# Two-layer transformer forward pass with mixed attention, PEER layer and MLP

A Trainium2 kernel in raw Bass, and a series of changes to it. Each change is traced through the code, then its result is given.

SP streams each weight block through a ring of four `raw` slots; ScalarE rounds a slot into `w_hi`, the Vector engine subtracts to get `w_lo`, and PE multiplies both with split activations, raising `chunk_used` once per chunk. Between the projections, PE, ScalarE and the Vector engine pipeline the attention heads over the eight PSUM banks, with semaphores such as `scored`, `exp_made` and `head_out` handing over each head. In the PEER section the Vector engine and Pool build one-hot operands in 32 batches per half, PE sums them into gates, and ScalarE copies them to `gates_w`. Nested `ExitStack` groups place attention and PEER buffers over `x_hi`, `x_lo`, `a_hi` and `a_lo`, so semaphore waits must keep the tenants of those bytes apart.

## The inputs

The reference program's inputs, by name, type and shape:

~~~text
x: float32 [1, 256, 2048]
attn_norm_gain: float32 [1, 2048]
w_in: float32 [1, 2048, 6160]
forget_bias: float32 [1, 16]
fox_out_gain: float32 [1, 1024]
dil_out_gain: float32 [1, 1024]
w_out: float32 [1, 2048, 2048]
ffn_norm_gain: float32 [1, 2048]
peer_query: float32 [1, 2048, 2048]
peer_sub_keys: float32 [1, 8, 2, 128, 128]
peer_down: float32 [1, 16384, 2048]
peer_up: float32 [1, 16384, 2048]
final_norm_gain: float32 [2048]
norm_mix_2: float32 [1, 2048]
w_in_2: float32 [1, 2048, 5136]
swa_sinks_2: float32 [1, 12]
rel_bias_2: float32 [32, 12]
gla_gate_w_2: float32 [1, 16, 384]
gla_gate_b_2: float32 [1, 384]
gla_norm_2: float32 [1, 192]
swa_out_norm_2: float32 [1, 768]
sb_out_norm_2: float32 [1, 512]
w_out_2: float32 [1, 2048, 2048]
norm_mlp_2: float32 [1, 2048]
w_mlp_in_2: float32 [1, 2048, 8192]
w_mlp_out_2: float32 [1, 8192, 2048]
norm_final_2: float32 [2048]
~~~

## The kernel

This version passes the check below. Parts that the changes do not touch are left out, as marked.

~~~python
from contextlib import ExitStack
import numpy as np
import concourse.bass as bass
from concourse import mybir
ALU = mybir.AluOpType
ACT = mybir.ActivationFunctionType
F32 = mybir.dt.float32
F32R = mybir.dt.float32r
BF16 = mybir.dt.bfloat16
U32 = mybir.dt.uint32
AX = mybir.AxisListType.X
P = 128
S = 256
NT = S // P
D = 2048
KT = D // P
HD = 64
EPS = 1e-6
NEG = -1e30
SUB = 8
RING = 4
WIDE = 512
IN1 = 6160
FQ, FK, FV, FG, DQ, DK, DV = 0, 1024, 2048, 3072, 3088, 4112, 5136
FOX_H = DIL_H = 16
IN2 = 5136
AQ, AK, AV, BQ, BK, BV, BR, BL, CQ, CK, CV = 0, 768, 1024, 1280, 1664, 2048, 2816, 3584, 3600, 4112, 4624
SWA_H, SWA_G = 12, 3
GLA_H, GLA_K, GLA_V, GLA_R = 4, 96, 192, 16
SB_H = 8
PH, TOPK, NKEY = 8, 16, 128
HALF_J = 64
N1, NB1 = 440, 14
N2, NB2 = 428, 12
PEER_ROUNDS, MLP_ROUNDS = 8, 4
C_IDENT, C_IOTA = 0, 128
K_UTRI, K_ONES, K_SUF, K_GTRI, K_GBLK, K_COS, K_SIN, K_HALF, K_MASK, K_COUNT, K_STRICT = (
    0, 128, 256, 384, 512, 640, 656, 672, 674, 1058, 1442)
K_COLS = 1570
TW = 383
def fixed_constants():
    out = np.zeros((P, 256), np.float32)
    out[:, C_IDENT:C_IDENT + P] = np.eye(P)
    out[:, C_IOTA:C_IOTA + P] = np.arange(P)
    return out
# ... lines 46 to 83 left out
def build(nc, a, out):
    ctx = ExitStack()
    with ctx:
        def sb(name, shape, dt=F32, stack=ctx):
            return stack.enter_context(nc.sbuf_tensor(name, shape, dt))
        def sem(name):
            return ctx.enter_context(nc.semaphore(name))
# ... lines 91 to 121 left out
        gates_w = big[:, 0:S * HALF_J]
        hid = big[:, 17184:18208].rearrange("p (t n) -> p t n", t=NT)
        with ExitStack() as part:
            x_hi = sb("x_hi", [P, KT, S], F32R, part)
            x_lo = sb("x_lo", [P, KT, S], F32R, part)
            a_hi = sb("a_hi", [P, KT, S], F32R, part)
            a_lo = sb("a_lo", [P, KT, S], F32R, part)
        with ExitStack() as part:
            sb("beside", [P, 2 * KT * S], F32, part)
            one1 = sb("one1", [P, 4, 8, P], F32, part)
            is2 = sb("is2", [P, 4, 8, HALF_J], F32, part)
            one2 = sb("one2", [P, 4, 8, HALF_J], F32, part)
        with ExitStack() as part:
            qkT = sb("qkT", [HD, 2, 2 * S], F32, part)
            prob = sb("prob", [P, 2, 3 * P], F32, part)
            probT = sb("probT", [P, 2, 3 * P], F32, part)
            hs = sb("hs", [P, 4, 5, 2], F32, part)
            fg = sb("fg", [P, 4, 2, 16], F32, part)
            cumT = sb("cumT", [16, 2, S], F32, part)
            rope = sb("rope", [P, 4, 32, 8], F32, part)
            biased = sb("biased", [P, 2, 3 * P], F32, part)
            g_log = sb("g_log", [P, NT, 384], F32, part)
            g_tmp = sb("g_tmp", [P, 384], F32, part)
            q_dec = sb("q_dec", [P, NT, 384], F32, part)
            k_inv = sb("k_inv", [P, NT, 384], F32, part)
        with ExitStack() as part:
            sb("beside_x", [P, 2 * KT * S], F32, part)
            kc = sb("kc", [P, K_COLS], F32, part)
            mask_b = sb("mask_b", [P, 3 * P], BF16, part)
            fbias = sb("fbias", [P, 16], F32, part)
            sinks = sb("sinks", [P, SWA_H], F32, part)
            buck = sb("buck", [33, TW + 1], F32, part)
            rel = sb("rel", [33, SWA_H], F32, part)
            relrow = sb("relrow", [SWA_H, TW + 1], F32, part)
            gw = sb("gw", [33, 384], F32, part)
            blT = sb("blT", [33, S], F32, part)
            k_end = sb("k_end", [P, NT, 2, 384], F32, part)
            with ExitStack() as swa:
                bias_t = sb("bias_t", [P, SWA_H, S], F32, swa)
            g_dec = sb("g_dec", [GLA_K, 4], F32, part)
            qdT = sb("qdT", [GLA_K, 4, P], F32, part)
            state = sb("state", [GLA_K, 4, GLA_V], F32, part)
            g_sc = sb("g_sc", [P, P], F32, part)
            sbw = sb("sbw", [P, 4, 3 * P], F32, part)
        with ExitStack() as part:
            sb("beside_qk", [P, 1024], F32, part)
            sbz = sb("sbz", [P, 4, 3 * P], F32, part)
# ... lines 169 to 171 left out
        ps = ctx.enter_context(nc.psum_tensor("ps", [P, 8, 512], F32))
        ps_flat = ps[:].rearrange("p b n -> p (b n)")
        rel_rows = nc.dram_tensor("rel_rows", (SWA_H, P, TW + 1), F32, kind="Internal").ap()
        hid_rows = nc.dram_tensor("hid_rows", (4 * PEER_ROUNDS, P, NT * WIDE), F32, kind="Internal").ap()
        ident = fix[:, C_IDENT:C_IDENT + P]
        iota = fix[:, C_IOTA:C_IOTA + P]
        def KC(at, n=P):
            return kc[:, at:at + n]
# ... lines 180 to 186 left out
        gain_loaded, small_loaded, stats_set = sem("gain_loaded"), sem("small_loaded"), sem("stats_set")
        rows_stored, bias_loaded = sem("rows_stored"), sem("bias_loaded")
        squared, var_made, rooted, normed = sem("squared"), sem("var_made"), sem("rooted"), sem("normed")
        x_turned, x_hi_made, x_lo_made = sem("x_turned"), sem("x_hi_made"), sem("x_lo_made")
        qk_turned, qk_copied, scored = sem("qk_turned"), sem("qk_copied"), sem("scored")
        max_made, exp_made, counted = sem("max_made"), sem("exp_made"), sem("counted")
        p_turned, p_copied, pv_made, head_out = sem("p_turned"), sem("p_copied"), sem("pv_made"), sem("head_out")
        gate_abs, gate_soft, gate_log = sem("gate_abs"), sem("gate_soft"), sem("gate_log")
        cum_made, cum_copied, roped = sem("cum_made"), sem("cum_copied"), sem("roped")
        act_step, dve_step, pool_step = sem("act_step"), sem("dve_step"), sem("pool_step")
        masks_made, rel_ready, rel_made, row_copied = sem("masks_made"), sem("rel_ready"), sem("rel_made"), sem("row_copied")
        pq_turned, pq_copied, sc_made, sc_copied = sem("pq_turned"), sem("pq_copied"), sem("sc_made"), sem("sc_copied")
        gate_diff, gate_exp, chosen_made = sem("gate_diff"), sem("gate_exp"), sem("chosen_made")
        ch_turned, ch_copied = sem("ch_turned"), sem("ch_copied")
        one1_made, is2_made, one2_made, g_summed, g_copied = sem("one1_made"), sem("is2_made"), sem("one2_made"), sem("g_summed"), sem("g_copied")
        bl_turned, bl_copied, gpre_made = sem("bl_turned"), sem("bl_copied"), sem("gpre_made")
        gla_abs, gla_soft, gla_log = sem("gla_abs"), sem("gla_soft"), sem("gla_log")
        gla_sum, gla_exp, gla_ops = sem("gla_sum"), sem("gla_exp"), sem("gla_ops")
        gla_dec, gla_decexp = sem("gla_dec"), sem("gla_decexp")
# ... lines 206 to 221 left out
        def after(name):
            b, x, y, nb = sections[name]
            kind = {"in1": (1, 0), "query": (1, 0), "in2": (1, 0), "out1": (0, 1), "out2": (0, 1)}.get(name, (.5, .5))
            return b + nb, x + int(nb * kind[0]), y + int(nb * kind[1])
        def bank(parity, t):
            return 2 * parity + t
# ... lines 228 to 237 left out
        GATES_AT = {0: 74, 1: 4}
        def batches_at(half, pos):
            return [m for m in range(32) if GATES_AT[half] + 3 * m // 2 == pos]
        def static(v):
            return isinstance(v, int)
# ... lines 243 to 250 left out
            def load(B, c, src):
                q = SUB * B + c
                if not static(q) or q >= RING:
                    sp.wait_ge(lo_made, q - RING + 1)
                n = src.shape[1] * src.shape[2]
                sp.dma_start(raw[:, c % RING, 0:n], src.rearrange("p k n -> p (k n)")).then_inc(raw_loaded[c % RING], 16)
            def gemm(name, w):
                b0, _, _, nb = sections[name]
                def blk(b, parity):
                    for c in range(SUB):
                        load(b0 + b, c, w[b, c])
                over_blocks(sp, nb, blk)
            def rounds(name, first_round, count, w_in, w_out):
                b0 = sections[name][0]
                def one(r):
                    for i in range(8):
                        for c in range(SUB):
                            w = w_in if i < 4 else w_out
                            load(b0 + 8 * r + i, c, w[4 * (first_round + r) + i % 4, c])
                one(0)
                with sp.Fori(1, count) as r:
                    one(r)
# ... lines 273 to 276 left out
            def phase(up, nd, nu):
                for i in range(4):
                    for c in range(SUB):
                        w = a["peer_up"][4 * nu + i, c] if up else a["peer_down"][4 * nd + i, c]
                        load(b0 + 4 * (nd + nu) + i, c, w)
# ... lines 282 to 299 left out
        def _(pool):
            steps = [0]
            def step(ins):
                steps[0] += 1
                ins.then_inc(pool_step, 1)
                pool.wait_ge(pool_step, steps[0])
            def spread(dst, row):
                return pool.dma_start(dst, row.partition_broadcast(P))
            pool.dma_start(fix[:], a["fix"]).then_inc(fix_loaded, 16)
            pool.dma_start(h[:], a["x"][0].rearrange("(t p) d -> p t d", p=P)).then_inc(x_loaded, 16)
            spread(gain, a["attn_norm_gain"][0]).then_inc(gain_loaded, 16)
            pool.dma_start(kc[:], a["kc"]).then_inc(kc_loaded, 16)
            spread(fbias[:], a["forget_bias"][0]).then_inc(small_loaded, 16)
            pool.wait_ge(normed, NT * 1)
            spread(gain[:, 0:1024], a["fox_out_gain"][0]).then_inc(gain_loaded, 16)
            spread(gain[:, 1024:2048], a["dil_out_gain"][0]).then_inc(gain_loaded, 16)
            pool.wait_ge(normed, NT * 2)
            spread(gain, a["ffn_norm_gain"][0]).then_inc(gain_loaded, 16)
            pool.wait_ge(chunk_used, SUB * after("query")[0])
            pool.dma_start(skT, a["peer_sub_keys"]).then_inc(small_loaded, 16)
            for half in range(2):
                base = 32 * half
                def batch(n, slot, half=half, base=base):
                    pool.wait_ge(is2_made, base + n + 1)
                    at = bass.ds(8 * n, 8)
                    nc.gpsimd.tensor_tensor(
                        one2[:, slot], is2[:, slot],
                        chosenT[:, 2, at].unsqueeze(2).to_broadcast([P, 8, HALF_J]), ALU.mult).then_inc(one2_made, 1)
                with pool.Fori(0, 8) as i:
                    for slot in range(4):
                        batch(4 * i + slot, slot)
            pool.wait_ge(added_out, after("peer")[2])
            spread(gain, a["final_norm_gain"]).then_inc(gain_loaded, 16)
            pool.wait_ge(normed, NT * 4)
            spread(gain, a["norm_mix_2"][0]).then_inc(gain_loaded, 16)
            step(nc.gpsimd.memset(gw[:], 0.0))
            step(nc.gpsimd.memset(blT[:], 0.0))
            step(nc.gpsimd.memset(blT[32:33, :], 1.0))
            nc.gpsimd.memset(rel[32:33, :], 1.0).then_inc(rel_ready, 1)
            pool.dma_start(kc[:], a["kc"]).then_inc(kc_loaded, 16)
            pool.dma_start(rel[0:32, :], a["rel_bias_2"]).then_inc(small_loaded, 16)
            pool.dma_start(buck[:], a["buck"]).then_inc(small_loaded, 16)
            pool.dma_start(gw[0:GLA_R, :], a["gla_gate_w_2"][0]).then_inc(small_loaded, 16)
            pool.dma_start(gw[32:33, :], a["gla_gate_b_2"]).then_inc(small_loaded, 16)
            spread(sinks[:], a["swa_sinks_2"][0]).then_inc(small_loaded, 16)
            pool.wait_ge(row_copied, 1)
            for p in range(4):
                pool.dma_start(rel_rows[:, 32 * p:32 * p + 32, :],
                               relrow[:].unsqueeze(1).to_broadcast([SWA_H, 32, TW + 1])).then_inc(rows_stored, 16)
            pool.wait_ge(rows_stored, 64)
            sheared = rel_rows.rearrange("h q x -> h (q x)")[:, 127:127 + P * TW]
            sheared = sheared.rearrange("h (q x) -> q h x", x=TW)[:, :, 0:S]
            pool.dma_start(bias_t[:], sheared).then_inc(bias_loaded, 16)
            pool.wait_ge(normed, NT * 5)
            spread(gain[:, 0:768], a["swa_out_norm_2"][0]).then_inc(gain_loaded, 16)
            for i in range(GLA_H):
                spread(gain[:, 768 + GLA_V * i:768 + GLA_V * (i + 1)], a["gla_norm_2"][0]).then_inc(gain_loaded, 16)
            spread(gain[:, 1536:2048], a["sb_out_norm_2"][0]).then_inc(gain_loaded, 16)
            pool.wait_ge(normed, NT * 6)
            spread(gain, a["norm_mlp_2"][0]).then_inc(gain_loaded, 16)
            pool.wait_ge(normed, NT * 7)
            spread(last_gain, a["norm_final_2"]).then_inc(gain_loaded, 16)
        def split_hi(act, B, c, n):
            q = SUB * B + c
            act.wait_ge(raw_loaded[c % RING], 16 * (2 * B + c // RING + 1))
            if not static(q) or q >= RING:
                act.wait_ge(chunk_used, q - RING + 1)
            act.activation(w_hi[:, c % RING, 0:2 * n], raw[:, c % RING, 0:2 * n], ACT.Copy).then_inc(hi_made, 1)
        def split_lo(dve, B, c, n):
            q = SUB * B + c
            dve.wait_ge(hi_made, q + 1)
            nc.vector.tensor_tensor(w_lo[:, c % RING, 0:2 * n], raw[:, c % RING, 0:2 * n],
                                    w_hi[:, c % RING, 0:2 * n].bitcast(F32), ALU.subtract).then_inc(lo_made, 1)
        @block.scalar
        def _(act):
            steps = [0]
            def step(ins):
                steps[0] += 1
                ins.then_inc(act_step, 1)
                act.wait_ge(act_step, steps[0])
            def norm(k):
# ... lines 381 to 383 left out
                if k in (1,):
                    act.wait_ge(head_out, FOX_H + DIL_H)
                if k in (2, 3, 6, 7):
                    act.wait_ge(added_out, after({2: "out1", 3: "peer", 6: "out2", 7: "mlp"}[k])[2])
                if k == 4:
                    act.wait_ge(normed, NT * 4)
                if k == 5:
                    act.wait_ge(head_out, FOX_H + DIL_H + SWA_H + SB_H)
                    act.wait_ge(go_copied, GLA_H * NT)
                last = None
# ... lines 394 to 400 left out
            def turn_hi(k):
                for g in range(8):
                    act.wait_ge(x_turned, 8 * k + g + 1)
                    act.activation(x_hi[:, 2 * g:2 * g + 2, :].rearrange("p k s -> p (k s)"), ps[:, 4 + g % 2, :],
                                   ACT.Copy).then_inc(x_hi_made, 1)
            def drain(B, parity, n, dst):
                act.wait_ge(chunk_used, SUB * (B + 1))
                for t in range(NT):
                    last = act.activation(dst(t), ps[:, bank(parity, t), 0:n], ACT.Copy)
                last.then_inc(copied_out, 1)
            def gemm(name, n, dst):
                b0, _, _, nb = sections[name]
                def place(b):
                    return lambda t: dst[:, t, bass.ds(b * n, n)]
                def blk(b, parity):
                    for c in range(SUB):
                        if c == 3 and dst is not None and not (static(b) and b == 0):
                            drain(b0 + b - 1, 1 - parity, n, place(b - 1))
                        split_hi(act, b0 + b, c, n)
# ... lines 420 to 422 left out
            def rounds(name, h0, count, func):
                b0 = sections[name][0]
                def one(r):
                    for i in range(8):
                        B = b0 + 8 * r + i
                        for c in range(SUB):
                            if c == 3 and 1 <= i <= 4:
                                act.wait_ge(chunk_used, SUB * B)
                                before = h0 + 4 * r + i - 1
                                if not static(before) or before > 0:
# ... lines 433 to 441 left out
                def split_hidden(r, i):
                    pair = ps[:, 4 + 2 * (i % 2):6 + 2 * (i % 2), :].rearrange("p b n -> p (b n)")
                    act.wait_ge(hid_turned, h0 + 4 * r + i + 1)
                    act.activation(pair, pair, ACT.Square).then_inc(hid_full, 1)
                    act.wait_ge(hid_full, h0 + 4 * r + i + 1)
                    act.activation(a_hi[:, 4 * i:4 * i + 4, :].rearrange("p k s -> p (k s)"), pair,
                                   ACT.Copy).then_inc(hid_hi, 1)
                one(0)
                with act.Fori(1, count) as r:
                    one(r)
            def copy_qk(i):
                act.wait_ge(qk_turned, i + 1)
                if i >= 2:
                    act.wait_ge(scored, i - 1)
                act.activation(qkT[:, i % 2, :], ps[0:HD, 6 + i % 2, :], ACT.Copy).then_inc(qk_copied, 1)
            def exp_head(i, sink=None):
                act.wait_ge(max_made, i + 1)
                if i >= 2:
# ... lines 460 to 468 left out
                last.then_inc(exp_made, 1)
            act.wait_ge(fix_loaded, 16)
            act.activation(ident_b[:], ident, ACT.Copy).then_inc(masks_made, 1)
            act.wait_ge(stats_set, 1)
            norm(0)
            turn_hi(0)
            gemm("in1", N1, proj1)
            act.wait_ge(gate_abs, 1)
            step(act.activation(fg[:, 2], fg[:, 1], ACT.Exp, scale=-1.0))
            act.activation(fg[:, 3], fg[:, 2], ACT.Ln, bias=1.0).then_inc(gate_soft, 1)
            act.wait_ge(cum_made, 1)
            act.activation(cumT[:, 0, :], ps[0:16, 0, 0:S], ACT.Copy, scale=8.0)
            act.activation(cumT[:, 1, :], ps[0:16, 0, 0:S], ACT.Copy, scale=-8.0).then_inc(cum_copied, 1)
            for n in range(FOX_H + DIL_H + 1):
                if n < FOX_H + DIL_H:
                    copy_qk(n)
                if n >= 1:
                    exp_head(n - 1)
            norm(1)
            turn_hi(1)
            gemm("out1", WIDE, None)
            norm(2)
            turn_hi(2)
            gemm("query", WIDE, pq)
            for g in range(8):
                act.wait_ge(pq_turned, g + 1)
                act.activation(pqT[:, 2 * g:2 * g + 2, :].rearrange("p k s -> p (k s)"), ps[:, 4 + g % 2, :],
                               ACT.Copy).then_inc(pq_copied, 1)
            for n in range(8):
                t, g = n // 4, n % 4
                act.wait_ge(sc_made, n + 1)
                act.activation(sc[:, t, 4 * g:4 * g + 4, :].rearrange("p g n -> p (g n)"), ps[:, 6 + n % 2, :],
                               ACT.Copy).then_inc(sc_copied, 1)
            b0, c0, _, _ = sections["peer"]
            def spill(n):
                act.wait_ge(copied_out, c0 + n + 1)
                act.dma_start(hid_rows[n], hid.rearrange("p t n -> p (t n)")).then_inc(spilled, 16)
            def reload(n):
                act.wait_ge(spilled, 16 * (n + 1))
                if not static(n) or n > 0:
                    act.wait_ge(hid_turned, n)
                act.dma_start(back[:].rearrange("p t n -> p (t n)"), hid_rows[n]).then_inc(reloaded, 16)
            def split_gated(n, pair):
                act.wait_ge(hid_full, n + 1)
                act.activation(a_hi[:, 4 * pair[0]:4 * pair[0] + 4, :].rearrange("p k s -> p (k s)"),
                               ps[:, pair[1]:pair[1] + 2, :].rearrange("p b n -> p (b n)"), ACT.Copy).then_inc(hid_hi, 1)
            def copy_gates(half, n):
                act.wait_ge(g_summed, 32 * half + n + 1)
                act.activation(gates_w[:, 8 * HALF_J * n:8 * HALF_J * (n + 1)], ps[:, 6 + n % 2, :], ACT.Copy).then_inc(g_copied, 1)
            def phase(up, nd, nu, prev_up, fill_next, extra=None, more=True):
                for i in range(4):
                    for c in range(SUB):
                        if c == 3 and not (prev_up if i == 0 else up) and not (static(nd) and nd == 0 and i == 0):
                            n = 4 * nd + i - 1
                            act.wait_ge(chunk_used, SUB * (b0 + 4 * (nd + nu) + i))
                            if not static(n) or n > 0:
                                act.wait_ge(spilled, 16 * n)
# ... lines 526 to 552 left out
            def beside(base, half):
                def extra(pos):
# ... lines 555 to 560 left out
                    if half == 0 and pos == 71:
                        act.wait_ge(ch_turned, 3)
                        for s in range(3):
                            act.activation(chosenT[:, s, :], ps[:, 4 + s // 2, S * (s % 2):S * (s % 2) + S], ACT.Copy).then_inc(ch_copied, 1)
                    for n in batches_at(half, pos - 4):
                        copy_gates(half, n)
# ... lines 567 to 581 left out
            act.wait_ge(rel_made, 1)
            act.activation(relrow[:], ps[0:SWA_H, 0, 0:TW + 1], ACT.Copy).then_inc(row_copied, 1)
            act.wait_ge(row_copied, 1)
            norm(4)
# ... lines 586 to 594 left out
            act.wait_ge(pool_step, 3)
            act.activation(blT[0:GLA_R, :], ps[0:GLA_R, 0, 0:S], ACT.Copy).then_inc(bl_copied, 1)
            for t in range(NT):
                act.wait_ge(gla_abs, t + 1)
                step(act.activation(k_inv[:, t], g_log[:, t], ACT.Exp, scale=-1.0))
                act.activation(q_dec[:, t], k_inv[:, t], ACT.Ln, bias=1.0).then_inc(gla_soft, 1)
            for t in range(NT):
                act.wait_ge(gla_sum, t + 1)
                act.activation(q_dec[:, t], ps[:, 0, 0:384], ACT.Exp)
                act.activation(k_inv[:, t], ps[:, 0, 0:384], ACT.Exp, scale=-1.0).then_inc(gla_exp, 1)
                act.wait_ge(gla_ops, 2 * t + 1)
                act.activation(k_end[:, t, 1], k_end[:, t, 0], ACT.Exp).then_inc(gla_exp, 1)
            for hh in range(GLA_H):
                act.wait_ge(gla_dec, hh + 1)
                act.activation(g_dec[:], ps[0:GLA_K, 0, 0:4], ACT.Exp).then_inc(gla_decexp, 1)
                for t in range(NT):
                    n = NT * hh + t
                    act.wait_ge(gt_made, n + 1)
                    act.activation(qdT[:, 2:4, :].rearrange("p a s -> p (a s)"), ps[0:GLA_K, 1, 0:S], ACT.Copy).then_inc(gt_copied, 1)
                    act.wait_ge(go_made, n + 1)
                    act.activation(mix[:, t, 768 + GLA_V * hh:768 + GLA_V * (hh + 1)], ps[:, 4, 0:GLA_V],
                                   ACT.Copy).then_inc(go_copied, 1)
            first = FOX_H + DIL_H + SWA_H
            for n in range(SB_H + 4):
# ... lines 619 to 639 left out
        def _(dve):
            V = nc.vector
            steps = [0]
            def step(ins):
                steps[0] += 1
                ins.then_inc(dve_step, 1)
                dve.wait_ge(dve_step, steps[0])
# ... lines 647 to 669 left out
            def turn_lo(k):
                for g in range(8):
                    dve.wait_ge(x_hi_made, 8 * k + g + 1)
                    V.tensor_tensor(x_lo[:, 2 * g:2 * g + 2, :].rearrange("p k s -> p (k s)"), ps[:, 4 + g % 2, :],
                                    x_hi[:, 2 * g:2 * g + 2, :].rearrange("p k s -> p (k s)").bitcast(F32),
                                    ALU.subtract).then_inc(x_lo_made, 1)
            def add_block(B, parity, at):
                dve.wait_ge(chunk_used, SUB * (B + 1))
                for t in range(NT):
                    last = V.tensor_tensor(h[:, t, at * WIDE:(at + 1) * WIDE], ps[:, bank(parity, t), :],
                                           h[:, t, at * WIDE:(at + 1) * WIDE], ALU.add)
                last.then_inc(added_out, 1)
            def gemm(name, n, adds):
                b0, _, _, nb = sections[name]
                def blk(b, parity):
                    for c in range(SUB):
                        if c == 3 and adds and b > 0:
                            add_block(b0 + b - 1, 1 - parity, b - 1)
                        split_lo(dve, b0 + b, c, n)
# ... lines 689 to 691 left out
            def rounds(name, h0, count):
                b0 = sections[name][0]
                def rest(r, i):
                    dve.wait_ge(hid_hi, h0 + 4 * r + i + 1)
                    pair = ps[:, 4 + 2 * (i % 2):6 + 2 * (i % 2), :].rearrange("p b n -> p (b n)")
                    V.tensor_tensor(a_lo[:, 4 * i:4 * i + 4, :].rearrange("p k s -> p (k s)"), pair,
                                    a_hi[:, 4 * i:4 * i + 4, :].rearrange("p k s -> p (k s)").bitcast(F32),
                                    ALU.subtract).then_inc(hid_lo, 1)
                def one(r, first):
                    for i in range(8):
                        B = b0 + 8 * r + i
# ... lines 703 to 714 left out
            def max_head(i):
                dve.wait_ge(scored, i + 1)
                if i >= 4:
                    dve.wait_ge(head_out, i - 3)
                s, src = hs[:, i % 4], ps[:, 4 + i % 2]
                V.reduce_max(s[:, 0, 0:1], src[:, 0:P], AX)
                step(V.reduce_max(s[:, 0, 1:2], src[:, P:3 * P], AX))
                V.tensor_scalar(s[:, 1, :], s[:, 0, :], -(HD ** -0.5), None, ALU.mult).then_inc(max_made, 1)
            def max_swa(i):
                j = i - FOX_H - DIL_H
# ... lines 725 to 734 left out
            def count_head(i):
                dve.wait_ge(exp_made, i + 1)
                s = hs[:, i % 4]
                for n, (at, w) in enumerate(((0, P), (P, 2 * P))):
                    last = V.tensor_tensor_reduce(prob[:, i % 2, at:at + w], prob[:, i % 2, at:at + w],
                                                  KC(K_COUNT + at, w), 1.0, 0.0, ALU.mult, ALU.add, s[:, 2, n:n + 1])
                last.then_inc(counted, 1)
            def copy_p(i):
                dve.wait_ge(p_turned, i + 1)
                if i >= 2:
                    dve.wait_ge(pv_made, i - 1)
                V.tensor_copy(probT[:, i % 2, :], ps[:, i % 2, 0:3 * P]).then_inc(p_copied, 1)
# ... lines 747 to 759 left out
            gemm("in1", N1, False)
            dve.wait_ge(copied_out, after("in1")[1])
            dve.wait_ge(small_loaded, 16)
            step(V.tensor_tensor(fg[:, 0], proj1[:, :, FG:FG + 16], fbias[:].unsqueeze(1).to_broadcast([P, NT, 16]), ALU.add))
            step(V.tensor_scalar(fg[:, 1], fg[:, 0], -1.0, None, ALU.mult))
            V.tensor_tensor(fg[:, 1], fg[:, 1], fg[:, 0], ALU.max).then_inc(gate_abs, 1)
            dve.wait_ge(gate_soft, 1)
            V.scalar_tensor_tensor(out=fg[:, 0], in0=fg[:, 0], scalar=0.0, in1=fg[:, 3], op0=ALU.min,
                                   op1=ALU.subtract).then_inc(gate_log, 1)
            dve.wait_ge(kc_loaded, 16)
            V.tensor_copy(mask_b[:], KC(K_MASK, 3 * P)).then_inc(masks_made, 1)
            for t in range(NT):
                qk = proj1[:, t, DQ:DQ + 2 * 1024].rearrange("p (n d) -> p n d", d=HD)
                x1, x2 = qk[:, :, 0:8], qk[:, :, 8:16]
                cos = KC(K_COS + 8 * t, 8).unsqueeze(1).to_broadcast([P, 32, 8])
                sin = KC(K_SIN + 8 * t, 8).unsqueeze(1).to_broadcast([P, 32, 8])
                V.tensor_tensor(rope[:, 0], x1, cos, ALU.mult)
                V.tensor_tensor(rope[:, 1], x2, sin, ALU.mult)
                V.tensor_tensor(rope[:, 2], x2, cos, ALU.mult)
                step(V.tensor_tensor(rope[:, 3], x1, sin, ALU.mult))
                V.tensor_tensor(x1, rope[:, 0], rope[:, 1], ALU.subtract)
# ... lines 781 to 798 left out
            def best(v, i, vals, work):
                step(V.max(v[:, 0:8], vals))
                V.max_index(i[:, 0:8].bitcast(U32), v[:, 0:8], vals)
                step(V.match_replace(work, v[:, 0:8], vals, -3.0e38))
                step(V.max(v[:, 8:16], work))
                step(V.max_index(i[:, 8:16].bitcast(U32), v[:, 8:16], work))
            def best_keys(t, g):
                if g % 4 == 0:
                    dve.wait_ge(sc_copied, 4 * t + g // 4 + 1)
                best(top_v[:, t, g], top_i[:, t, g], sc[:, t, g, :], scr[:, 0:NKEY])
            def all_sums(t):
                sums = cand.rearrange("p (g a b) -> p g a b", g=PH, a=TOPK)
                for g in range(PH):
                    last = V.tensor_tensor(sums[:, g], top_v[:, t, 2 * g].unsqueeze(2).to_broadcast([P, TOPK, TOPK]),
                                           top_v[:, t, 2 * g + 1].unsqueeze(1).to_broadcast([P, TOPK, TOPK]), ALU.add)
                step(last)
            def best_pairs(t, g):
                best(best_v[:, t, g], best_c[:, t, g], cand[:, 256 * g:256 * g + 256], scr)
            bv = big[:, 1536:1792].rearrange("p (g k) -> p g k", k=TOPK)
            def ranks():
# ... lines 819 to 824 left out
                step(V.tensor_copy(gsum[:, 0, :].unsqueeze(2), bv[:, :, 0:1]))
                V.tensor_tensor(bv, bv, gsum[:, 0, :].unsqueeze(2).to_broadcast([P, 16, TOPK]), ALU.subtract).then_inc(gate_diff, 1)
            def look_up(s, t, part):
                hot = cand.rearrange("p (n k) -> p n k", k=TOPK)
# ... lines 829 to 838 left out
            def softmax_gates():
                dve.wait_ge(gate_exp, 1)
                step(V.tensor_reduce(gsum[:, 0, :], bv, AX, ALU.add))
                step(V.reciprocal(gsum[:, 1, :], gsum[:, 0, :]))
                V.tensor_tensor(chosen[:, 2].rearrange("p t (g k) -> p (t g) k", k=TOPK), bv,
                                gsum[:, 1, :].unsqueeze(2).to_broadcast([P, 16, TOPK]), ALU.mult).then_inc(chosen_made, 1)
            def search(pos):
                if pos < 32:
# ... lines 847 to 851 left out
                    ranks()
                elif pos < 63:
                    n = pos - 51
                    look_up(n // 6, n // 3 % 2, n % 3)
                elif pos == 63:
                    softmax_gates()
            def batch(half, n):
                if half == 0 and n == 0:
                    dve.wait_ge(ch_copied, 3)
                if half == 1 and n == 0:
                    dve.wait_ge(chunk_used, SUB * (b0 + 40))
                if half or n >= 4:
                    dve.wait_ge(g_summed, 32 * half + n - 3)
                at = slice(8 * n, 8 * n + 8)
                V.tensor_tensor(one1[:, n % 4], iota.unsqueeze(1).to_broadcast([P, 8, P]),
                                chosenT[:, 0, at].unsqueeze(2).to_broadcast([P, 8, P]), ALU.is_equal).then_inc(one1_made, 1)
                V.tensor_tensor(is2[:, n % 4],
                                iota[:, HALF_J * half:HALF_J * half + HALF_J].unsqueeze(1).to_broadcast([P, 8, HALF_J]),
                                chosenT[:, 1, at].unsqueeze(2).to_broadcast([P, 8, HALF_J]), ALU.is_equal).then_inc(is2_made, 1)
            b0 = sections["peer"][0]
            def fill(n, g, local):
                dve.wait_ge(hid_turned, n + 1)
                pair = ps[:, 4 + 2 * (g % 2):6 + 2 * (g % 2), :].rearrange("p b (k s) -> p (b k) s", s=S)
                V.tensor_tensor(pair, pair, gates[:, bass.ds(16 * local + 4 * g, 4), :], ALU.mult).then_inc(hid_full, 1)
            def rest(n, g):
                dve.wait_ge(hid_hi, n + 1)
                pair = ps[:, 4 + 2 * (g % 2):6 + 2 * (g % 2), :].rearrange("p b n -> p (b n)")
                V.tensor_tensor(a_lo[:, 4 * g:4 * g + 4, :].rearrange("p k s -> p (k s)"), pair,
                                a_hi[:, 4 * g:4 * g + 4, :].rearrange("p k s -> p (k s)").bitcast(F32),
                                ALU.subtract).then_inc(hid_lo, 1)
            def phase(up, nd, nu, prev_up, fill_next, half, extra=None):
                for i in range(4):
                    B = b0 + 4 * (nd + nu) + i
# ... lines 885 to 909 left out
            def beside(base, half):
                def extra(pos):
                    pos += base
                    if half == 0:
                        search(pos)
                    for n in batches_at(half, pos):
                        batch(half, n)
                    if half == 0 and pos == 124 or half == 1 and pos == 60:
                        dve.wait_ge(g_copied, 32 * half + 32)
                return extra
# ... lines 920 to 959 left out
            for t in range(NT):
                dve.wait_ge(gla_exp, 2 * t + 1)
                step(V.tensor_copy(g_tmp[:], ps[:, 1, 0:384]))
                V.tensor_tensor(k_end[:, t, 0], g_tmp[:], ps[:, 0, 0:384], ALU.subtract).then_inc(gla_ops, 1)
                step(V.scalar_tensor_tensor(out=q_dec[:, t], in0=q_dec[:, t], scalar=GLA_K ** -0.5,
                                            in1=proj2[:, t, BQ:BQ + 384], op0=ALU.mult, op1=ALU.mult))
# ... lines 966 to 968 left out
                step(V.tensor_scalar(k_end[:, t, 0], g_tmp[:], KC(K_HALF, 1), None, ALU.mult))
                V.tensor_scalar(k_end[:, t, 1], g_tmp[:], KC(K_HALF + 1, 1), None, ALU.mult).then_inc(gla_ops, 1)
            for hh in range(GLA_H):
                dve.wait_ge(gla_decexp, hh + 1)
# ... lines 973 to 1043 left out
        def _(pe):
# ... lines 1045 to 1056 left out
            def chunk(B, parity, c, n, hi, lo):
                pe.wait_ge(lo_made, SUB * B + c + 1)
                for kk in range(2):
                    k = 2 * c + kk
                    wh = w_hi[:, c % RING, kk * n:kk * n + n]
                    wl = w_lo[:, c % RING, kk * n:kk * n + n]
                    for t in range(NT):
# ... lines 1064 to 1067 left out
                        last = mm(o, xl, wh, start=False, stop=(k == KT - 1))
                last.then_inc(chunk_used, 1)
            def gemm(name, k, n, kind):
                b0, acts, adds, nb = sections[name]
                pe.wait_ge(x_lo_made, 8 * k + 8)
                sem_, base = (copied_out, acts) if kind == "act" else (added_out, adds)
                def blk(b, parity):
                    if not static(b) or b >= 2:
                        pe.wait_ge(sem_, base + b - 1)
                    for c in range(SUB):
                        chunk(b0 + b, parity, c, n, x_hi, x_lo)
# ... lines 1079 to 1111 left out
            def turn_qk(i, src, q, k):
                if i >= 2:
                    pe.wait_ge(qk_copied, i - 1)
                for n, at in enumerate((q, k)):
                    for t in range(NT):
                        last = pe.transpose(ps[0:HD, 6 + i % 2, n * S + t * P:n * S + t * P + P], src[:, t, at:at + HD], ident)
                last.then_inc(qk_turned, 1)
            def score(i, fox=None, masked=True):
                pe.wait_ge(qk_copied, i + 1)
                if i >= 2:
                    pe.wait_ge(exp_made, i - 1)
                o, q, k = ps[:, 4 + i % 2], qkT[:, i % 2, 0:S], qkT[:, i % 2, S:2 * S]
                for t, at, w in ((0, 0, P), (1, P, S)):
                    o_t = o[:, at:at + w]
                    last = mm(o_t, q[:, t * P:t * P + P], k[:, 0:w], start=True, stop=not (masked or fox is not None))
                    if fox is not None:
                        hot = fix[0:16, C_IDENT + fox:C_IDENT + fox + 1]
                        mm(o_t, cumT[:, 0, t * P:t * P + P], hot.to_broadcast([16, w]), start=False, stop=False)
                        mm(o_t, hot.to_broadcast([16, P]), cumT[:, 1, 0:w], start=False, stop=False)
                        last = mm(o[:, at + w - P:at + w], ident_b[:], caus, start=False, stop=True)
                    elif masked:
                        last = mm(o_t, ident_b[:], mask_b[:, at:at + w], start=False, stop=True)
                last.then_inc(scored, 1)
            def turn_p(i, due, count):
                pe.wait_ge(due, count)
                if i >= 2:
                    pe.wait_ge(p_copied, i - 1)
                for b in range(3):
                    last = pe.transpose(ps[:, i % 2, b * P:b * P + P], prob[:, i % 2, b * P:b * P + P], ident)
                last.then_inc(p_turned, 1)
            def pv(i, due, count, pT, v0, v1):
                pe.wait_ge(due, count)
                if i >= 2:
                    pe.wait_ge(head_out, i - 1)
                o = ps[:, 2 + i % 2]
                mm(o[:, 0:HD], pT[:, 0:P], v0, start=True, stop=True)
                mm(o[:, HD:2 * HD], pT[:, P:2 * P], v0, start=True, stop=False)
                mm(o[:, HD:2 * HD], pT[:, 2 * P:3 * P], v1, start=False, stop=True).then_inc(pv_made, 1)
            pe.wait_ge(fix_loaded, 16)
            turn(0, lambda: pe.wait_ge(normed, NT * 1))
            gemm("in1", 0, N1, "act")
            pe.wait_ge(gate_log, 1)
            lf = fg[:, 0]
            mm(ps[0:16, 0, 0:P], lf[:, 0, :], KC(K_UTRI), start=True, stop=True)
            mm(ps[0:16, 0, P:S], lf[:, 0, :], KC(K_ONES), start=True, stop=False)
            mm(ps[0:16, 0, P:S], lf[:, 1, :], KC(K_UTRI), start=False, stop=True).then_inc(cum_made, 1)
            pe.wait_ge(cum_copied, 1)
            pe.wait_ge(masks_made, 2)
            caus = mask_b[:, 0:P]
            pe.wait_ge(roped, NT)
            heads = FOX_H + DIL_H
            for n in range(heads + 3):
                if n < heads:
                    f = n < FOX_H
                    m = n if f else n - FOX_H
                    turn_qk(n, proj1, (FQ if f else DQ) + HD * m, (FK if f else DK) + HD * m)
                if 1 <= n <= heads:
                    score(n - 1, n - 1 if n - 1 < FOX_H else None)
# ... lines 1170 to 1204 left out
            def turn_chosen():
                pe.wait_ge(chosen_made, 1)
                for s in range(3):
                    for t in range(NT):
                        last = pe.transpose(ps[:, 4 + s // 2, S * (s % 2) + t * P:S * (s % 2) + t * P + P], chosen[:, s, t], ident)
                    last.then_inc(ch_turned, 1)
            def batch(half, n):
                pe.wait_ge(one1_made, 32 * half + n + 1)
                pe.wait_ge(one2_made, 32 * half + n + 1)
                if half == 1 and n == 0:
                    pe.wait_ge(hid_lo, 16)
                if half or n >= 2:
                    pe.wait_ge(g_copied, 32 * half + n - 1)
                for j in range(8):
                    last = mm(ps[:, 6 + n % 2, HALF_J * j:HALF_J * (j + 1)], one1[:, n % 4, j, :], one2[:, n % 4, j, :],
                              start=True, stop=True)
                last.then_inc(g_summed, 1)
            def turn_back(n, g):
                pe.wait_ge(reloaded, 16 * (n + 1))
                if not static(n) or n >= 2:
                    pe.wait_ge(hid_lo, n - 1)
                for jj in range(4):
                    for t in range(NT):
                        last = pe.transpose(ps[:, 4 + 2 * (g % 2) + jj // 2, (jj % 2) * S + t * P:(jj % 2) * S + t * P + P],
                                            back[:, t, jj * P:jj * P + P], ident)
                last.then_inc(hid_turned, 1)
            def phase(up, nd, nu, prev_up, fill_next, extra=None):
                for i in range(4):
                    if (prev_up if i < 2 else up):
# ... lines 1234 to 1247 left out
                def extra(pos):
                    pos += base
                    if half == 0 and pos == 67:
                        turn_chosen()
                    for n in batches_at(half, pos + 1):
                        batch(half, n)
                    if half == 0 and pos == 122 or half == 1 and pos == 58:
                        pe.wait_ge(g_copied, 32 * half + 32)
# ... lines 1256 to 1366 left out
def blocks_of(w, n):
    k, m = w.shape
    return w.reshape(k // 256, 2, P, m // n, n).transpose(3, 0, 2, 1, 4)
def kernel(**inputs):
# ... lines 1371 to 1392 left out
    for name, v in arrays.items():
        maps[f"in_{name}"] = v = np.ascontiguousarray(v)
        aps[name] = nc.dram_tensor(f"in_{name}", v.shape, mybir.dt.from_np(v.dtype), kind="ExternalInput").ap()
    out = nc.dram_tensor("out_0", (1, S, D), F32, kind="ExternalOutput").ap()
# ... lines 1397 to 1399 left out
~~~

## The check

Each version is built for the chip and then run in the instruction-level simulator with its race detector on. The run must end, and the outputs must be finite and agree with the reference within bounds. A version can fail by a data race (a PSUM bank conflict among them), a semaphore race, a deadlock, NaN or inf, wrong values, a read of memory that it has not written, or a refusal by the build. The simulator fills memory that was never written with NaN and refuses most reads of bytes that still belong to an earlier tile.

## Change 1, to the kernel above

~~~diff
--- before.py
+++ after.py
@@ -137,7 +137,10 @@
             probT = sb("probT", [P, 2, 3 * P], F32, part)
             hs = sb("hs", [P, 4, 5, 2], F32, part)
             fg = sb("fg", [P, 4, 2, 16], F32, part)
-            cumT = sb("cumT", [16, 2, S], F32, part)
+            c8 = sb("c8", [16, S], F32, part)
+            c_rest = sb("c_rest", [16, S], F32, part)
+            c_mid = sb("c_mid", [16, S], BF16, part)
+            c_parts = sb("c_parts", [80, 2, S], BF16, part)
             rope = sb("rope", [P, 4, 32, 8], F32, part)
             biased = sb("biased", [P, 2, 3 * P], F32, part)
             g_log = sb("g_log", [P, NT, 384], F32, part)
@@ -156,6 +159,8 @@
             gw = sb("gw", [33, 384], F32, part)
             blT = sb("blT", [33, S], F32, part)
             k_end = sb("k_end", [P, NT, 2, 384], F32, part)
+            with ExitStack() as fox:
+                pick = sb("pick", [80, FOX_H, S], BF16, fox)
             with ExitStack() as swa:
                 bias_t = sb("bias_t", [P, SWA_H, S], F32, swa)
             g_dec = sb("g_dec", [GLA_K, 4], F32, part)
@@ -193,6 +198,7 @@
         p_turned, p_copied, pv_made, head_out = sem("p_turned"), sem("p_copied"), sem("pv_made"), sem("head_out")
         gate_abs, gate_soft, gate_log = sem("gate_abs"), sem("gate_soft"), sem("gate_log")
         cum_made, cum_copied, roped = sem("cum_made"), sem("cum_copied"), sem("roped")
+        pick_made, c_split = sem("pick_made"), sem("c_split")
         act_step, dve_step, pool_step = sem("act_step"), sem("dve_step"), sem("pool_step")
         masks_made, rel_ready, rel_made, row_copied = sem("masks_made"), sem("rel_ready"), sem("rel_made"), sem("row_copied")
         pq_turned, pq_copied, sc_made, sc_copied = sem("pq_turned"), sem("pq_copied"), sem("sc_made"), sem("sc_copied")
@@ -310,6 +316,12 @@
             spread(gain, a["attn_norm_gain"][0]).then_inc(gain_loaded, 16)
             pool.dma_start(kc[:], a["kc"]).then_inc(kc_loaded, 16)
             spread(fbias[:], a["forget_bias"][0]).then_inc(small_loaded, 16)
+            pool.wait_ge(fix_loaded, 16)
+            nc.gpsimd.memset(pick[:], 0.0).then_inc(pick_made, 1)
+            pool.wait_ge(pick_made, 1)
+            for at in (0, 32, 64):
+                nc.gpsimd.tensor_copy(pick[at:at + 16], fix[at:at + 16, C_IDENT + at:C_IDENT + at + 16].unsqueeze(2)
+                                      .to_broadcast([16, FOX_H, S])).then_inc(pick_made, 1)
             pool.wait_ge(normed, NT * 1)
             spread(gain[:, 0:1024], a["fox_out_gain"][0]).then_inc(gain_loaded, 16)
             spread(gain[:, 1024:2048], a["dil_out_gain"][0]).then_inc(gain_loaded, 16)
@@ -477,8 +489,7 @@
             step(act.activation(fg[:, 2], fg[:, 1], ACT.Exp, scale=-1.0))
             act.activation(fg[:, 3], fg[:, 2], ACT.Ln, bias=1.0).then_inc(gate_soft, 1)
             act.wait_ge(cum_made, 1)
-            act.activation(cumT[:, 0, :], ps[0:16, 0, 0:S], ACT.Copy, scale=8.0)
-            act.activation(cumT[:, 1, :], ps[0:16, 0, 0:S], ACT.Copy, scale=-8.0).then_inc(cum_copied, 1)
+            act.activation(c8[:], ps[0:16, 0, 0:S], ACT.Copy, scale=8.0).then_inc(cum_copied, 1)
             for n in range(FOX_H + DIL_H + 1):
                 if n < FOX_H + DIL_H:
                     copy_qk(n)
@@ -766,8 +777,17 @@
             dve.wait_ge(gate_soft, 1)
             V.scalar_tensor_tensor(out=fg[:, 0], in0=fg[:, 0], scalar=0.0, in1=fg[:, 3], op0=ALU.min,
                                    op1=ALU.subtract).then_inc(gate_log, 1)
+            step(V.memset(c_parts[:], 0.0))
             dve.wait_ge(kc_loaded, 16)
             V.tensor_copy(mask_b[:], KC(K_MASK, 3 * P)).then_inc(masks_made, 1)
+            dve.wait_ge(cum_copied, 1)
+            step(V.tensor_copy(c_parts[0:16, 0], c8[:]))
+            step(V.tensor_tensor(c_rest[:], c8[:], c_parts[0:16, 0], ALU.subtract))
+            step(V.tensor_copy(c_mid[:], c_rest[:]))
+            V.tensor_copy(c_parts[32:48, 0], c_mid[:])
+            step(V.tensor_tensor(c8[:], c_rest[:], c_mid[:], ALU.subtract))
+            step(V.tensor_copy(c_parts[64:80, 0], c8[:]))
+            V.tensor_scalar(c_parts[:, 1], c_parts[:, 0], -1.0, None, ALU.mult).then_inc(c_split, 1)
             for t in range(NT):
                 qk = proj1[:, t, DQ:DQ + 2 * 1024].rearrange("p (n d) -> p n d", d=HD)
                 x1, x2 = qk[:, :, 0:8], qk[:, :, 8:16]
@@ -1125,9 +1145,8 @@
                     o_t = o[:, at:at + w]
                     last = mm(o_t, q[:, t * P:t * P + P], k[:, 0:w], start=True, stop=not (masked or fox is not None))
                     if fox is not None:
-                        hot = fix[0:16, C_IDENT + fox:C_IDENT + fox + 1]
-                        mm(o_t, cumT[:, 0, t * P:t * P + P], hot.to_broadcast([16, w]), start=False, stop=False)
-                        mm(o_t, hot.to_broadcast([16, P]), cumT[:, 1, 0:w], start=False, stop=False)
+                        mm(o_t, c_parts[:, 0, t * P:t * P + P], pick[:, fox, 0:w], start=False, stop=False)
+                        mm(o_t, pick[:, fox, 0:P], c_parts[:, 1, 0:w], start=False, stop=False)
                         last = mm(o[:, at + w - P:at + w], ident_b[:], caus, start=False, stop=True)
                     elif masked:
                         last = mm(o_t, ident_b[:], mask_b[:, at:at + w], start=False, stop=True)
@@ -1157,6 +1176,8 @@
             mm(ps[0:16, 0, P:S], lf[:, 1, :], KC(K_UTRI), start=False, stop=True).then_inc(cum_made, 1)
             pe.wait_ge(cum_copied, 1)
             pe.wait_ge(masks_made, 2)
+            pe.wait_ge(c_split, 1)
+            pe.wait_ge(pick_made, 4)
             caus = mask_b[:, 0:P]
             pe.wait_ge(roped, NT)
             heads = FOX_H + DIL_H
~~~

The change replaces `cumT` with three bf16 parts in `c_parts`, adds a one-hot `pick` built on Pool, and has `score` multiply the two for the forget bias. Two things are to be checked: whether the longer `qkT` group and `pick` overlap only buffers that are idle while they are live, and whether `c_split` and `pick_made` cover every write that `score` reads.

The `qkT` group took 30880 bytes per partition. `cumT` gives back 2048, and `c8`, `c_rest`, `c_mid` and `c_parts` take 3584, so the group ends at 32416, below the 32768 of `x_hi` plus `x_lo`. DVE passes `dve.wait_ge(copied_out, after("in1")[1])` before it clears `c_parts`, and `turn_hi(1)` follows a wait for 32 `head_out`. `pick` takes 8192 bytes where `bias_t` later takes 12288, inside `a_lo`. `rest` fills `a_lo` after `hid_hi`, which ScalarE raises behind `gemm("query", WIDE, pq)`, and `batch` writes `is2` there after `ch_copied`, also raised behind it. Both buffers have idle hosts.

Pool raises `pick_made` on the memset and on three copies, 1 + 3 = 4, the count PE awaits; `pool.wait_ge(pick_made, 1)` puts the memset first. `c_split` rides on the negation into `c_parts[:, 1]`, the last write. The copy into `c_parts[32:48, 0]` has no `step`, but two Vector operations closed by `step` follow before the negation reads it. Rows 16 to 31 and 48 to 63 hold zeros from both memsets.

Verdict: it passes the check.

Result: the version passed the check.

## Change 2, on top of change 1

~~~diff
--- before.py
+++ after.py
@@ -128,9 +128,13 @@
             a_lo = sb("a_lo", [P, KT, S], F32R, part)
         with ExitStack() as part:
             sb("beside", [P, 2 * KT * S], F32, part)
-            one1 = sb("one1", [P, 4, 8, P], F32, part)
-            is2 = sb("is2", [P, 4, 8, HALF_J], F32, part)
-            one2 = sb("one2", [P, 4, 8, HALF_J], F32, part)
+            one1 = sb("one1", [P, 4, 8, P], BF16, part)
+            is2 = sb("is2", [P, 4, 8, HALF_J], BF16, part)
+            one2 = sb("one2", [P, 4, 3, 8, HALF_J], BF16, part)
+            gate_b = sb("gate_b", [P, 3, S], BF16, part)
+            index_b = sb("index_b", [P, 2, S], BF16, part)
+            iota_b = sb("iota_b", [P, P], BF16, part)
+            gate_left = sb("gate_left", [P, S], F32, part)
         with ExitStack() as part:
             qkT = sb("qkT", [HD, 2, 2 * S], F32, part)
             prob = sb("prob", [P, 2, 3 * P], F32, part)
@@ -334,9 +338,11 @@
                 def batch(n, slot, half=half, base=base):
                     pool.wait_ge(is2_made, base + n + 1)
                     at = bass.ds(8 * n, 8)
-                    nc.gpsimd.tensor_tensor(
-                        one2[:, slot], is2[:, slot],
-                        chosenT[:, 2, at].unsqueeze(2).to_broadcast([P, 8, HALF_J]), ALU.mult).then_inc(one2_made, 1)
+                    for part in range(3):
+                        last = nc.gpsimd.tensor_tensor(
+                            one2[:, slot, part], is2[:, slot],
+                            gate_b[:, part, at].unsqueeze(2).to_broadcast([P, 8, HALF_J]), ALU.mult)
+                    last.then_inc(one2_made, 1)
                 with pool.Fori(0, 8) as i:
                     for slot in range(4):
                         batch(4 * i + slot, slot)
@@ -880,14 +886,22 @@
                     dve.wait_ge(ch_copied, 3)
                 if half == 1 and n == 0:
                     dve.wait_ge(chunk_used, SUB * (b0 + 40))
+                if n == 0:
+                    V.tensor_copy(index_b[:], chosenT[:, 0:2, :])
+                    V.tensor_copy(iota_b[:], iota)
+                    step(V.tensor_copy(gate_b[:, 0], chosenT[:, 2, :]))
+                    step(V.tensor_tensor(gate_left[:], chosenT[:, 2, :], gate_b[:, 0], ALU.subtract))
+                    step(V.tensor_copy(gate_b[:, 1], gate_left[:]))
+                    step(V.tensor_tensor(gate_left[:], gate_left[:], gate_b[:, 1], ALU.subtract))
+                    step(V.tensor_copy(gate_b[:, 2], gate_left[:]))
                 if half or n >= 4:
                     dve.wait_ge(g_summed, 32 * half + n - 3)
                 at = slice(8 * n, 8 * n + 8)
-                V.tensor_tensor(one1[:, n % 4], iota.unsqueeze(1).to_broadcast([P, 8, P]),
-                                chosenT[:, 0, at].unsqueeze(2).to_broadcast([P, 8, P]), ALU.is_equal).then_inc(one1_made, 1)
+                V.tensor_tensor(one1[:, n % 4], iota_b[:].unsqueeze(1).to_broadcast([P, 8, P]),
+                                index_b[:, 0, at].unsqueeze(2).to_broadcast([P, 8, P]), ALU.is_equal).then_inc(one1_made, 1)
                 V.tensor_tensor(is2[:, n % 4],
-                                iota[:, HALF_J * half:HALF_J * half + HALF_J].unsqueeze(1).to_broadcast([P, 8, HALF_J]),
-                                chosenT[:, 1, at].unsqueeze(2).to_broadcast([P, 8, HALF_J]), ALU.is_equal).then_inc(is2_made, 1)
+                                iota_b[:, HALF_J * half:HALF_J * half + HALF_J].unsqueeze(1).to_broadcast([P, 8, HALF_J]),
+                                index_b[:, 1, at].unsqueeze(2).to_broadcast([P, 8, HALF_J]), ALU.is_equal).then_inc(is2_made, 1)
             b0 = sections["peer"][0]
             def fill(n, g, local):
                 dve.wait_ge(hid_turned, n + 1)
@@ -1237,8 +1251,9 @@
                 if half or n >= 2:
                     pe.wait_ge(g_copied, 32 * half + n - 1)
                 for j in range(8):
-                    last = mm(ps[:, 6 + n % 2, HALF_J * j:HALF_J * (j + 1)], one1[:, n % 4, j, :], one2[:, n % 4, j, :],
-                              start=True, stop=True)
+                    for part in range(3):
+                        last = mm(ps[:, 6 + n % 2, HALF_J * j:HALF_J * (j + 1)], one1[:, n % 4, j, :],
+                                  one2[:, n % 4, part, j, :], start=(part == 0), stop=(part == 2))
                 last.then_inc(g_summed, 1)
             def turn_back(n, g):
                 pe.wait_ge(reloaded, 16 * (n + 1))
~~~

The change turns `one1`, `is2` and `one2` into bf16, splits the gates into three parts in `gate_b`, and sums three products per PSUM slice. Two things are to be checked: whether the bf16 indices and the three accumulated parts reproduce the fp32 result, and whether `gate_b`, `index_b` and `iota_b` hold the right data in each half, given the memory they share with `a_lo`.

`iota_b` holds 0 to 127, and bf16's eight significant bits hold every integer up to 256, so `ALU.is_equal` marks the same entries. `gate_left` carries each rounding remainder, so three 8-bit parts cover fp32's 24 bits, and multiplying by 0 or 1 is exact. Per `j`, part 0 starts and parts 1 and 2 add. The Trainium skill's PSUM page says that a start clears a bank's written bits and keeps its data; slice `j` has all three products before `j + 1` starts. The sum is the fp32 gate.

`one1`, `is2` and `one2` end at byte 24576 past the start of `a_hi`, and the four new buffers end at 28416, inside `a_lo`. The fill runs at `n == 0` of each half. In half 1 it stands behind `dve.wait_ge(chunk_used, SUB * (b0 + 40))`, which in the version it starts from already guards buffers covering all 32768 bytes. Pool's half 0 reads precede the 32 `g_copied` that DVE awaits at position 124, and its half 1 reads follow `is2_made`.

Verdict: it passes the check.

Result: the version passed the check.

## Change 3, on top of change 2

~~~diff
--- before.py
+++ after.py
@@ -884,9 +884,6 @@
             def batch(half, n):
                 if half == 0 and n == 0:
                     dve.wait_ge(ch_copied, 3)
-                if half == 1 and n == 0:
-                    dve.wait_ge(chunk_used, SUB * (b0 + 40))
-                if n == 0:
                     V.tensor_copy(index_b[:], chosenT[:, 0:2, :])
                     V.tensor_copy(iota_b[:], iota)
                     step(V.tensor_copy(gate_b[:, 0], chosenT[:, 2, :]))
@@ -894,6 +891,8 @@
                     step(V.tensor_copy(gate_b[:, 1], gate_left[:]))
                     step(V.tensor_tensor(gate_left[:], gate_left[:], gate_b[:, 1], ALU.subtract))
                     step(V.tensor_copy(gate_b[:, 2], gate_left[:]))
+                if half == 1 and n == 0:
+                    dve.wait_ge(chunk_used, SUB * (b0 + 40))
                 if half or n >= 4:
                     dve.wait_ge(g_summed, 32 * half + n - 3)
                 at = slice(8 * n, 8 * n + 8)
~~~

The change fills `index_b`, `iota_b` and `gate_b` only at the first batch of half 0, and puts the half 1 wait on `chunk_used` after that block. Two things are to be checked: whether the half 1 wait still precedes every write into memory shared with `a_hi` and `a_lo`, and whether the three filled buffers keep their contents from half 0 through half 1.

In half 1, DVE's writes in `batch` are `one1[:, n % 4]` and `is2[:, n % 4]`. Both come after `dve.wait_ge(chunk_used, SUB * (b0 + 40))`, which now follows the half 0 block. Pool's `one2` write follows `is2_made`, raised after that. The wait still precedes every half 1 write into the shared memory.

The fill now belongs to `if half == 0 and n == 0:` and is emitted once. Past the start of `a_hi`, `gate_b` begins at byte 24576, `index_b` at 26112 and `iota_b` at 27136; `a_lo` begins at 16384, so `iota_b` covers its bytes 10752 to 11008. `rest` writes `a_lo[:, 4 * g:4 * g + 4, :]`, 4096 bytes a call, and `g` equal to 2 covers bytes 8192 to 12288, all three buffers. PE's `pe.wait_ge(hid_lo, 16)` before its first half 1 batch counts 16 such calls, four passes over `a_lo`.

DVE's first half 1 comparison, into `one1[:, 0]`, then takes `iota_b[:]` as its first input. Those bytes now belong to `a_lo` and hold activation remainders, so the read is refused.

Verdict: it reads memory that it has not written, or goes out of bounds.

Result: the version read memory that it had not written, or went out of bounds.

~~~text
RuntimeError: Attempt to read data for sbuf tensor iota_b (id: 25) accessed memory that's potentially conflicting with
  - a_lo (line 88, 
~~~
